# A change to a kernel

A Trainium2 kernel in raw Bass. Each change is traced through the code before it is run; then its result is given, and at the end why.

## The inputs

From the reference program:

~~~python
D_MODEL = 1024
BATCH = 1
SEQ = 256
DEPTH = 1
GRID_W = 64
CTX_LEN = 256
HEAD_DIM = 128
N_Q_HEADS = 8
N_KV_HEADS = 2
Q_PER_KV = N_Q_HEADS // N_KV_HEADS
Q_BLOCK = 128
ROPE_THETA = 10000.0
GLA_HEADS = 4
GLA_DK = D_MODEL // (2 * GLA_HEADS)
GLA_DV = D_MODEL // GLA_HEADS
GLA_GATE_RANK = 16
GLA_GATE_NORM = 16.0
GLA_CHUNK = 64
D_FF = 4 * D_MODEL
EPS = 1e-6
IN_SIZES = (
    N_KV_HEADS * HEAD_DIM,
    N_KV_HEADS * HEAD_DIM,
    GLA_HEADS * GLA_DK,
    GLA_HEADS * GLA_DV,
    GLA_GATE_RANK,
    GLA_GATE_RANK,
    N_Q_HEADS * HEAD_DIM,
    GLA_HEADS * GLA_DK,
    GLA_HEADS * GLA_DV,
    D_MODEL,
    D_MODEL,
)
N_CTX_GROUPS = 6
D_IN = int(sum(IN_SIZES))
IN_OFFSETS = tuple(int(o) for o in np.cumsum(IN_SIZES)[:-1])
CTX_COLS = int(sum(IN_SIZES[:N_CTX_GROUPS]))
N_MIXERS = 2
MLSTM_HEADS = 4
MLSTM_DK = 128
MLSTM_DV = D_MODEL // MLSTM_HEADS
MLSTM_CHUNK = 128
QK_WIDTH = MLSTM_HEADS * MLSTM_DK
V_WIDTH = MLSTM_HEADS * MLSTM_DV
PLE_DIM = 256
def setup_inputs(seed=0):
    out = dict(first_inputs(seed))
    for name, value in second_inputs(seed + 1).items():
        if name != "x":
            out[name + "_2"] = value
    return out
def setup_inputs(seed=0):
    import zlib
    import numpy as np
    out = dict(_drawn_inputs(seed))
    spreads = {}
    factors = {'norm1': 8.0,
     'q_norm': 39.29,
     'k_norm': 37.984,
     'b_gk_fwd': 8.0,
     'w_gk_bwd': 2.804,
     'b_gk_bwd': 8.0,
     'gla_norm': 22.524,
     'norm2': 17.589,
     'norm_ple_2': 200.0,
     'ple_gate_b_2': 200.0,
     'norm_mix_2': 44.96,
     'norm_mlp_2': 8.0,
     'mlstm_head_norm_2': 64.0,
     'p_2': 8.0,
     'mlstm_b_gates_2': 4.643,
     'ple_w_2': 8.0,
     'ple_gate_w_2': 8.0}
    for name, (base, spread) in spreads.items():
        noise = np.random.default_rng([zlib.crc32(name.encode()), seed]).standard_normal(out[name].shape)
        drawn = base * np.exp(spread * noise) if base else spread * noise
        out[name] = jnp.asarray(drawn.astype(out[name].dtype))
    for name, factor in factors.items():
        out[name] = (out[name] * factor).astype(out[name].dtype)
    return out
~~~

## The kernel

This version passes the check below. Parts that the changes do not touch are left out, as marked.

~~~python
from contextlib import ExitStack
import concourse.bass as bass
from concourse import mybir
import numpy as np
F32 = mybir.dt.float32
F32R = mybir.dt.float32r
U8 = mybir.dt.uint8
I32 = mybir.dt.int32
NO_SIGN = 0x7FFFFFFF
ALU = mybir.AluOpType
ACT = mybir.ActivationFunctionType
AX = mybir.AxisListType.X
P = 128
D = 1024
KC = D // P
T = 256
TT = T // P
NC = 512
RAW = 4
EPS = 1e-6
HD = 128
# ... lines 22 to 24 left out
RANK = 16
# ... lines 26 to 30 left out
AK, GK, GV, LR, AQ, GQ, GO, GA, GG = 0, 512, 1024, 2048, 2080, 3104, 3616, 4640, 5664
C_N1, C_N2, C_MIX, C_MLP, C_PLE, C_GLA, C_HEAD, C_ADA = [KC * i for i in range(8)]
N_COLS = C_ADA + 48
MIXER1 = ["gq", "gk", "kv", "gv0", "gv1", "aq0", "aq1", "ga0", "go0", "go1", "ga1", "wba0", "wba1", "gg0", "gg1",
# ... lines 35 to 37 left out
FOUR_TILES = ("gv0", "gv1", "kv")
FEATURE_MAJOR = ("gq", "mq", "mk")
# ... lines 40 to 49 left out
SPLIT_AT = {n: i for i, n in enumerate(SPLIT)}
SUNIT_AT = {n: sum(UNITS_OF[m] for m in SPLIT[:i]) for i, n in enumerate(SPLIT)}
EARLY_UNITS = 16
RING = (1, 4, 5, 6, 7, 8, 0)
def group_kinds(n):
    if n.startswith("ada"):
        return [("fin", 0)]
    if n == "lr":
        return [("lr", 0)]
    if n == "gk":
# ... lines 60 to 71 left out
LATER = ("evac", "round", "cut", "att", "level", "gate", "log_decay", "decay", "gout", "gevac", "merge", "gstate", "mhead",
         "mgates")
def pieces(n, g):
    if n in ("gk", "gq") and group_kinds(n)[g][0] == "b":
        return 8
    return 4 if group_kinds(n)[g][0] in ("a", "b") else 1
class Plan:
    def __init__(self, steps):
        self.steps, self.sums = steps, []
    def split(self, name):
        n = UNITS_OF[name]
        return [s for j in range(n + 1) for s in (("round", name, j), ("cut", name, j - 1))
                if 0 <= s[2] < n]
    def group(self, n, g):
        return [("mm", n, g, q) for q in range(pieces(n, g))]
    def woven(self, n, side=(), ada=None):
        parts = [(g, q) for g in range(len(group_kinds(n))) for q in range(pieces(n, g))]
        rounds, cuts, sums = (((0, 3, 6, 9), (1, 4, 7, 10), ()) if len(parts) == 16 else
                              ((0, 2, 3, 5), (1, 3, 4, 6), ()) if ada is None else
                              ((0, 1, 2, 3), (1, 2, 3, 4), (4, 5, 6, 7)))
        after = SPLIT[SPLIT_AT[n] + 1]
        done = 0
        for i, (g, q) in enumerate(parts):
            self.steps.append(("mm", n, g, q))
            if i in rounds:
                self.steps.append(("round", after, rounds.index(i)))
            upto = (i + 1) * len(side) // len(parts)
            for s in side[done:upto]:
                self.steps += s if isinstance(s, list) else [s] if s else []
            done = upto
            if i in cuts:
                self.steps.append(("cut", after, cuts.index(i)))
            if i in sums:
                self.steps.append(("ada", ada, sums.index(i)))
            if q == pieces(n, g) - 1:
                self.steps.append(("evac", n, g))
                if g == 0:
                    for m in self.sums:
                        self.steps += [("mm", m, 0, 0), ("evac", m, 0)]
                    self.sums = []
        if ada is not None:
            self.sums = [f"ada{ada}"]
    def tile(self, n, between=(), last=False):
        groups = len(group_kinds(n))
        for g in range(groups):
            self.steps += self.group(n, g)
            late, units = [("evac", n, g)], []
            if g == groups - 1:
                units = [] if last else self.split(SPLIT[SPLIT_AT[n] + 2])
            steps = between[g] if g < len(between) else []
            if late[0] in steps:
                late = late[1:]
            i = steps.index(("units",)) if ("units",) in steps else None
            if i is not None:
                steps, units = steps[:i] + units + steps[i + 1:], []
            late += units
            for i, step in enumerate(steps):
                if step[0] not in LATER:
                    while late and late[0][0] == "evac":
                        self.steps.append(late.pop(0))
                self.steps.append(step)
                if late:
                    kind = late[0][0]
                    self.steps.append(late.pop(0))
                    if kind == "round" and late and late[0][0] == "cut":
                        self.steps.append(late.pop(0))
            self.steps += late
def level_steps():
    out = []
    for s in range(N_ITEMS + 3):
        h, e = s // PER_HEAD, s % PER_HEAD
        if e == 0 and h < GH:
            out.append(("decay", h))
        out.append(("level", s))
        if e == 2 and h + 1 < GH:
            out.append(("gate", h + 1))
        if e == 5 and h + 1 < GH:
            out.append(("log_decay", h + 1))
        if e == 0 and h > 0:
            out.append(("keep", h - 1))
        if e == 2 and h > 0:
            out.append(("queries", h - 1))
    return out
def out_steps():
    m = lambda h, i: ("merge", "gla", h, i)
    out = [("gout", 0), ("gevac", 0), m(0, 1), m(0, 2)]
    for h in range(1, GH):
        out += [("gout", h), ("gevac", h), m(h - 1, 3), m(h, 1), m(h - 1, 4), m(h, 2)]
    return out + [m(GH - 1, 3), m(GH - 1, 4)]
def p_cuts(n):
    return [s for j in range(5) for s in (("round", n, j), ("cut", n, j - 1)) if 0 <= s[2] < 4]
def mixer1_plan():
    strip = lambda *units: [("strip", u) for u in units]
    mm = lambda n, g, q, b: [("mm", n, g, 2 * q + b)]
# ... lines 166 to 189 stand in the diff
    a, b, c = (round(parts * i) for i in (2, 4, 6))
    p.woven("kv", lv[:a])
    p.woven("gv0", lv[a:b])
    p.woven("gv1", lv[b:c])
    k, q = ([("rope", x, i) for i in range(5)] for x in "kq")
    p.woven("aq0", lv[c:] + [k[0], k[1]])
    gs = [("gstate", j) for j in range(6)]
    p.woven("aq1", [gs[0], k[2], gs[1], k[3], gs[2], k[4], gs[3], q[0]])
    p.woven("ga0", [gs[4], q[1], gs[5], None, q[2], ("qkturn", 0), q[3]])
    p.woven("go0", [None, att[0], ("qkturn", 1), att[1], None] + att[2:6], ada=7)
    p.woven("go1", att[6:14], ada=8)
    out = out_steps()
    p.woven("ga1", att[14:] + [("gosilu",), ("sigmoid", "ga0"), ("explog",), ("gomul",)], ada=9)
    p.woven("wba0", out[:9], ada=4)
    p.woven("wba1", [("sigmoid", "ga1"), ("explog",)] + out[9:18], ada=5)
    p.woven("gg0", out[18:] + [("merge", "gla", h, 5) for h in range(2)])
    p.woven("gg1", [("merge", "gla", h, 5) for h in range(2, 4)] + [("sigmoid", "gg0")], ada=10)
    p.sums = []
    p.steps += [("sigmoid", "gg1"), ("explog",)]
    y = [("yturn", i) for i in range(4)]
    p.woven("wbg0", [None] * 6 + [y[0]] + [None])
    p.woven("wbg1", [("pload",), y[1]] + [None] * 3 + [y[2]] + [None] * 2)
    p.woven("wo0", [None, y[3], ("pcut", 0)] + [None] * 5)
    p.woven("wo1", [None, ("pcut", 1)] + [None] * 6)
    p.steps += [("mm", "pw", g, 0) for g in range(3)]
    return p.steps
def mixer2_plan():
    last = lambda j, t: ("last", "a", j, t)
    p = Plan([("round", "mq", 0), ("cut", "mq", 0), ("round", "mq", 1), ("cut", "mq", 1), ("round", "mq", 2),
              ("round", "mq", 3), last(0, 0), last(0, 1), last(1, 0), ("turn", "n3", (0, 1)), ("added", "a", 1, 0),
              last(1, 1), ("cut", "mq", 2)])
# ... lines 221 to 224 left out
    p.steps += [("mm", "mq", 0, 0), ("mm", "mq", 0, 1), ("turn", "n3", (2, 3)), ("cut", "mq", 3), ("round", "mk", 0), ("mm", "mq", 1, 0),
                ("mm", "mq", 1, 1), ("norm", "n3"), ("round", "mk", 1), ("cut", "mk", 0), ("mm", "mq", 0, 2),
                ("cut", "mk", 1), ("mm", "mq", 0, 3), ("evac", "mq", 0), gates(0), ("mm", "mq", 1, 2), ("round", "mk", 2),
                ("cut", "mk", 2), ("round", "mk", 3), ("cut", "mk", 3), gates("t"), ("mm", "mq", 1, 3), ("evac", "mq", 1)]
# ... lines 229 to 235 left out
    half = lambda i: [("round", e, i), ("cut", e, i)]
    p.steps += [("mm", o, 0, 0), ("mnorm", 1), half(0)[0], ("mm", o, 1, 0), ("sigmoid", "mo1"), half(0)[1],
                ("explog",), m[2][2], m[3][2], half(1)[0], ("mm", o, 0, 1), ("mm", o, 1, 1), half(1)[1],
                ("mm", e, 0, 0), m[2][3], m[2][4], ("mm", e, 1, 0), m[3][3], m[3][4], m[2][5], ("mm", e, 0, 1), m[3][5],
                ("mm", e, 1, 1)]
    p.steps += half(2) + half(3)
    p.steps += [("mm", o, 0, 2), ("mm", o, 0, 3), ("evac", o, 0), ("mm", o, 1, 2), ("mm", o, 1, 3), ("evac", o, 1),
                ("round", "bu0", 0), ("cut", "bu0", 0), ("round", "bu0", 1), ("mm", e, 0, 2), ("mm", e, 0, 3),
                ("evac", e, 0), ("turn", "n4", (0, 1)), ("cut", "bu0", 1), ("mm", e, 1, 2), ("mm", e, 1, 3), ("evac", e, 1)]
    return p.steps
def tail_plan():
    cuts = lambda n, js: [(kind, n, j) for j in js for kind in ("round", "cut")]
    p = Plan([("last", "b", 0, 0), ("last", "b", 0, 1)] + cuts("pg0", (2, 3))
             + [("last", "b", 1, 0), ("turn", "n5", (0, 1)), ("last", "b", 1, 1)] + cuts("pg1", (0, 1))
             + [("mm", "pg0", 0, 0), ("mm", "pg0", 0, 1), ("turn", "n5", (2, 3)), ("mm", "pg1", 0, 0), ("mm", "pg1", 0, 1),
                *cuts("pg1", (2, 3)), ("norm", "n5")]
             + [("mm", "pg0", 0, 2), ("mm", "pg0", 0, 3), ("evac", "pg0", 0), ("square", 0),
                ("mm", "pg1", 0, 2), ("mm", "pg1", 0, 3), ("evac", "pg1", 0), ("square", 1)])
    p.steps += p.group("pg0", 1) + [("evac", "pg0", 1), ("final", 0), ("gated", 2), ("square", 2)]
    p.steps += p.group("pg1", 1) + [("evac", "pg1", 1), ("final", 1)]
    return p.steps
PLAN1, PLAN2, PLAN3 = mixer1_plan(), mixer2_plan(), tail_plan()
ORDER = [s[1:3] for s in PLAN1 + [("mm", "pw", 3, 0), ("mm", "ada10", 0, 0)] + PLAN2 + PLAN3 if s[0] == "mm" and s[3] == 0]
GROUP_AT = {k: i for i, k in enumerate(ORDER)}
# ... lines 260 to 265 left out
ADA_ORDER = [s[1] for s in PLAN1 if s[0] == "ada" and s[2] == 0] + [11]
CUTS1 = [("pw", s[1]) if s[0] == "pcut" else (s[1] if s[0] == "cut" else f"ada{s[1]}", s[2])
         for s in PLAN1 if s[0] in ("cut", "ada", "pcut")]
# ... lines 269 to 271 left out
UNIT = {u: i for i, u in enumerate(CUTS)}
_first = [s[1:] for s in PLAN1 if s[0] == "round"][0:8]
HI_AT = {(n, j): _first.index((n, j)) if n in ("gk", "gq") else SUNIT_AT[n] + j for n in SPLIT for j in range(UNITS_OF[n])}
UNIT_AT = {n: UNIT[n, 0] for n, j in CUTS}
N_UNITS = len(CUTS)
TURNS = ["n0", "n1", "n2", "n3", "n4", "n5"]
TURN_AT = {n: i for i, n in enumerate(TURNS)}
SHIFTED = ("n0", "n1", "n2")
BLOCKS = [(n, b) for n in ("n0", "n1") for b in range(4)]
BLOCKS += [(n, b) for n in TURNS[2:] for b in range(4)]
BLOCK_AT = {k: i for i, k in enumerate(BLOCKS)}
# ... lines 283 to 288 left out
STAT_AT = {n: i for i, n in enumerate(["n0", "n1", "k", "q"] + HEADS_OF["gla"] + ["n2", "n3", "mix0", "mix1"]
# ... lines 290 to 292 left out
SQ_AT = {n: i for i, n in enumerate(["n0", "n1", "n2", "n3", "n4", "n5"])}
LAST_GROUP = ("pg1", 1)
RES_AT = {"n2": 0, "n3": 4, "n4": 8, "n5": 12, "out": 16}
PIECES = [(t, j) for j in range(2) for t in range(TT)]
OUT_PIECES = [(t, j) for t in range(TT) for j in range(2)]
OUT_HALVES = [(0, NC)], [(0, NC)], [(0, NC)], [(0, NC // 2), (NC // 2, NC)]
QK_BLOCKS = (tuple(zip(range(4), (7, 6, 4, 5))), ((4, 7), (5, 6)))
SCALED_LATER = ("n3", "n4", "n5")
# ... lines 301 to 303 left out
def build(nc, a, out):
    with ExitStack() as ctx:
        def sb(name, shape, dt=F32):
            return ctx.enter_context(nc.sbuf_tensor(name, shape, dt))
        def sem(name):
            return ctx.enter_context(nc.semaphore(name))
# ... lines 310 to 319 left out
        res = sb("res", [P, TT, D])
# ... lines 321 to 323 left out
        mods = sb("mods", [P, 48, 2])
# ... lines 325 to 328 left out
        stat = sb("stat", [P, 8, 16])
# ... lines 330 to 334 left out
        psum = [ctx.enter_context(nc.psum_tensor(f"bank{i}", [P, NC], F32)) for i in range(8)]
# ... lines 336 to 342 left out
        ctx_in = tiles2(10)
        junk = slots(9)
# ... lines 345 to 349 left out
        kv = slots(7, 2).rearrange("p (t n) -> p t n", t=4)
# ... lines 351 to 363 left out
        gx_s = [res[:, :, :].rearrange("p t n -> p (t n)")[:, h * 512:(h + 1) * 512].rearrange("p (b i) -> p b i", b=4)
# ... lines 365 to 440 left out
        x_in, ctx_loaded = ([sem(f"{n}{t}") for t in range(TT)] for n in ("x_in", "ctx_loaded"))
# ... lines 442 to 452 left out
        sq_act, var_ready, guess_ready = sem("sq_act"), sem("var_ready"), sem("guess_ready")
# ... lines 454 to 488 left out
        block = ctx.enter_context(nc.Block())
        def wait_cut(eng, u):
            eng.wait_ge(unit_cut, u + 1)
        def wait_block(eng, name, b):
            e, count = Y_AT[name, b]
            eng.wait_ge(turn_y_act if e else turn_y_dve, count)
        def gain_shift(name):
            return {"n0": (gains[:, 0], mods[:, 0:KC, 0]), "n1": (gains[:, 1], mods[:, 0:KC, 1]),
                    "n2": (gains[:, 2], mods[:, 24:32, 0])}[name]
        def wait_landed(eng, round_, slot):
            eng.wait_ge(raw_in[slot], 16 * round_ + 16)
        def wait_used(eng, n):
            if n[1] == "u":
                eng.wait_ge(hid_done, UP0[n[0]] + 2 * int(n[2:]) + 2)
            elif n[1] == "d":
                eng.wait_ge(down_done, (FF_STEPS - 1) * "ab".index(n[0]) + int(n[2:]) + 1)
            else:
                last = len(group_kinds(n)) - 1
                eng.wait_ge(group_done, GROUP_AT[n, last] + 1)
        @block.sync
        def _(sp):
            stream = a["stream"]
            tokens = lambda name: a[name].rearrange("a (t p) n -> p (a t) n", p=P)
            def early(p):
                if p >= len(RING):
                    sp.wait_ge(strips_done, p - len(RING) + 1)
                sp.dma_start(early_unit(p), a["early"][p]).then_inc(ada_in[p], 16)
            def unit(u):
# ... lines 517 to 522 stand in the diff
                early(p)
            for u in range(3):
                unit(u)
            for p in range(4, 8):
                early(p)
            unit(3)
# ... lines 529 to 541 stand in the diff
            with sp.Fori(0, rounds) as i:
                for s in range(RAW):
                    wait_cut(sp, RAW * i + (first - RAW + s))
                    sp.dma_start(raw[:, s], stream[RAW * i + (first + s)]).then_inc(raw_in[s], 16)
            for u in range(first + rounds * RAW, N_UNITS):
                wait_cut(sp, u - RAW)
                sp.dma_start(raw[:, u % RAW], stream[u]).then_inc(raw_in[u % RAW], 16)
            for t in range(TT):
                sp.wait_ge(out_dve, t + 1)
                sp.dma_start(out[0, t * P:(t + 1) * P, 0:NC], x_out[:, t, 0:NC]).then_inc(stored, 16)
            sp.wait_ge(stored, 32 * TT)
        @block.gpsimd
        def _(pool):
            def cuts(tiles):
                for n in tiles:
                    if CUTS[UNIT_AT[n] - 1][0] not in POOL_CUTS:
                        wait_cut(pool, UNIT_AT[n] - 1)
                    for j in range(UNITS_OF[n]):
                        u, at = UNIT_AT[n] + j, slice(2 * j, 2 * j + 2)
                        pool.wait_ge(hi_done, HI_AT[n, j] + 1)
                        pool.tensor_tensor(w_lo[:, SPLIT_AT[n] % 2, at], raw[:, u % RAW],
                                           w_hi[:, SPLIT_AT[n] % 2, at].bitcast(F32), ALU.subtract).then_inc(unit_cut, 1)
            wait_cut(pool, UNIT["gk", 3])
            pool.wait_ge(strips_done, EARLY_UNITS)
            pool.dma_start(consts[:, 1:6], a["consts"][:, 1:6]).then_inc(params_in, 16)
            for target, name in ((small[:, 0:384], "small"), (wgk, "wgk"), (rope[:, :, :, :], "rope"),
                                 (mask_in, "lvl_mask"), (lr_x[4 * RANK:4 * RANK + 1, :], "ones_row")):
# ... lines 569 to 575 left out
            pool.dma_start(res[:, :, :], a["x"].rearrange("a (t p) n -> p (a t) n", p=P)).then_inc(x_again, 16)
            pool.dma_start(p_in, a["p_t"]).then_inc(p_loaded, 16)
            cuts(POOL_CUTS)
            pool.wait_ge(res_ready, RES_AT["n4"] + 4)
# ... lines 580 to 583 left out
            pool.wait_ge(res_ready, RES_AT["out"] + 2)
            pool.tensor_tensor(x_out[:, 0, NC:D], res[:, 0, NC:D], fin_row[:, NC:D], ALU.mult).then_inc(x_gained, 1)
# ... lines 586 to 592 left out
        def _(pe):
            def product(o, w, x, x_cols, n_cols, start, stop, feature_major=False, shared=False):
# ... lines 595 to 597 left out
                for m, (xs, ws) in enumerate(pairs):
# ... lines 599 to 602 left out
            def keep_awake(bank, n, columns=NC):
                moving = consts[:, 0:4, :].rearrange("p m n -> p (m n)")[:, 0:columns]
                for _ in range(n):
                    pe.matmul(bank[:, 0:columns], ident, moving, start=True, stop=True)
# ... lines 607 to 614 left out
            def mm(n, g, q):
# ... lines 616 to 618 left out
                if n in ("pg0", "pg1") and q == 0:
                    pe.wait_ge(res_ready, RES_AT["n5"] + 1 + PIECES.index((i % 4 // 2, i % 2)))
# ... lines 621 to 623 left out
                if n == "gk" and g == 2 and q in (0, 2):
                    pe.wait_ge(turn_done, BLOCK_AT["n1", 1 + q] + 1)
                if g == 0 and q == 0:
                    if n == "wba0":
                        pe.wait_ge(ot_lo, QH)
                    if n in ("lr", "pw"):
                        pe.wait_ge(small_lo_done, 2 if n == "lr" else 3)
                base = T if n in RIGHT_HALF else 0
                def wait_chunks(k):
                    if n in ("wbg0", "wmo0"):
                        pe.wait_ge(head_lo, k // 2 + (1 if n == "wbg0" else 1 + GH))
                    if n == "gk":
                        pe.wait_ge(turn_done, BLOCK_AT["n0", k // 2] + 1)
# ... lines 637 to 647 left out
                elif kind == "lr":
# ... lines 649 to 653 left out
                elif kind == "p":
                    t, j = which
                    wait_cut(pe, UNIT[n, j])
                    for k in range(2):
                        w = (pw_w[0][j][:, 2 * k:2 * k + 2], pw_w[1][j][:, 2 * k:2 * k + 2])
                        x = [v[:, k, t * P:(t + 1) * P] for v in p_cut]
                        for m, (xs, ws) in enumerate(((x[1], w[0]), (x[0], w[0]), (x[0], w[1]))):
# ... lines 661 to 679 left out
                elif n in ("gk", "gq", "mq"):
# ... lines 681 to 698 left out
            def turn(name, quarters=range(4)):
                i = TURN_AT[name]
                source = res if name in SCALED_LATER else x_norm2 if name == "n2" else x_norm
                if name == "n3" and quarters[0] == 0:
                    pe.wait_ge(relu_done, UP0["b"])
                for b in quarters:
                    t, half = b % TT, b // TT
                    keep_awake(psum[3 if name == "n1" else 7], AWAKE.get((name, b), 0))
                    if name in SCALED_LATER:
                        pe.wait_ge(res_ready, RES_AT[name] + b + 1)
# ... lines 709 to 712 left out
                    if name == "n1":
# ... lines 714 to 721 left out
                    for k in range(4):
                        c = (4 * half + k) * P
                        last = pe.transpose(psum[4 + b][:, k * P:(k + 1) * P], source[:, t, c:c + P], ident)
                    last.then_inc(turned, 1)
                keep_awake(psum[3 if name == "n1" else 0], AWAKE.get((name, "end", quarters[-1]), 0))
# ... lines 727 to 733 left out
            def qk_turn(part):
# ... lines 735 to 737 left out
                for n, bank in QK_BLOCKS[part]:
                    if n >= 4:
                        pe.wait_ge(qkt_act, n - 3)
                    for m in range(4):
                        if n < 2:
                            source = kv[:, m, n * HD:(n + 1) * HD]
                        else:
                            h, t = 2 * (n - 2) + m // 2, m % 2
                            source = q_in[:, t, h * HD:(h + 1) * HD]
                        last = pe.transpose(psum[bank][:, m * P:(m + 1) * P], source, ident)
                    last.then_inc(qkt_done, 1)
            def attention(i):
# ... lines 750 to 761 left out
                if 0 <= j < N_ATT:
# ... lines 763 to 767 left out
                    for c in range(4):
                        last = pe.matmul(psum[7][:, t * P:(t + 1) * P], kv[:, c, c0:c0 + HD], prob_t[:, c, :],
# ... lines 770 to 815 left out
            def gla_gate(h):
                if h == 0:
                    pe.wait_ge(evac_act, EVAC["lr", 0][1])
# ... lines 819 to 824 left out
            def gla_level(s):
# ... lines 826 to 829 left out
                if n == 0:
                    pe.wait_ge(evac_act, EVAC["gq", 1][1])
# ... lines 832 to 879 left out
            def first_up(tag, name):
                ts, i = SPLIT_AT[tag + "u0"] % 2, TURN_AT[name]
                if tag == "a":
                    turn(name, (0, 1))
                    mm("pw", 3, 0)
                    turn(name, (2, 3))
                    mm("ada10", 0, 0)
                for half in range(2):
                    pe.wait_ge(turn_done, 4 * i + 2 + 2 * half)
                    for g in range(2):
# ... lines 890 to 900 left out
                        elif g == 0 and tag == "b":
                            turn(name, (2, 3))
# ... lines 903 to 994 left out
            def m_head(part, h):
# ... lines 996 to 1015 left out
                elif part == "c":
# ... lines 1017 to 1025 left out
                    for (d, t), parts in terms.items():
                        c0, o = (0, 0) if t == 0 else (P, DV + 1)
                        for n, (j, c) in enumerate(parts):
# ... lines 1029 to 1032 left out
                    for (d, t), parts in terms.items():
                        if t == 0:
                            continue
                        for n, (j, c) in enumerate(parts):
# ... lines 1037 to 1039 left out
            def strip(p):
                part, unit = p % 4, early_unit(p).rearrange("p (k n) -> p k n", k=4)
                half = slice(T * (part % 2), T * (part % 2) + T)
                if p == 0:
                    pe.wait_ge(silu_ready, 1)
                if part == 0 and p > 0:
                    pe.wait_ge(row_out, p // 4)
                pe.wait_ge(ada_in[p], 16)
                for k in range(4):
                    last = pe.matmul(psum[6][32 * k:32 * k + 32, half], silu_m[:, 4 * (part // 2) + k, :], unit[:, k, :],
                                     start=(part == 0), stop=(part >= 2), skip_group_check=True)
                last.then_inc(strips_done, 1)
            def flip(q):
# ... lines 1053 to 1062 left out
            def columns(q):
# ... lines 1064 to 1070 left out
            for step in PLAN1 + [("mlp", "a")] + PLAN2 + [("mlp", "b")] + PLAN3:
                kind = step[0]
                if kind == "mm":
                    mm(*step[1:])
                elif kind == "strip":
                    strip(step[1])
                elif kind == "flip":
                    flip(step[1])
                elif kind == "columns":
                    columns(step[1])
                elif kind == "turn":
                    turn(*step[1:])
# ... lines 1083 to 1092 left out
                elif kind == "gate":
# ... lines 1094 to 1107 left out
        def _(act):
            chained = [0]
            def chain(ins):
                chained[0] += 1
                ins.then_inc(act_chain, 1)
                act.wait_ge(act_chain, chained[0])
# ... lines 1114 to 1129 left out
            def evac(n, g):
                kind, which = group_kinds(n)[g]
                e, _ = EVAC[n, g]
                if n in ("pg0", "pg1"):
                    i = OUT_PIECES.index((which, int(n[2])))
                    for p, (lo, hi) in enumerate(OUT_HALVES[i]):
# ... lines 1136 to 1150 left out
                elif kind == "lr":
                    o, i = lr_x[0:4 * RANK, :], bank[0:4 * RANK, :]
                elif n == "gk" and kind == "a":
                    o = gk_ctx[:, which - 2, :]
                elif n in ("gk", "gq", "mq", "mk"):
                    o = {"gk": gk_x, "gq": gq_x, "mq": mq_t, "mk": mk_t}[n][:, 2 * which:2 * which + 2, :]
                    i = pair_view
                    scale = QK_SCALE if n == "gq" else 1.0
                elif n in ("gv0", "gv1"):
                    if (n, g) == ("gv0", 0):
                        act.wait_ge(masks_ready, 1)
                    o = gv[:, which, int(n[2]) * NC:(int(n[2]) + 1) * NC]
                elif n == "kv":
                    o = kv[:, which, :]
                elif n in ("ga0", "ga1", "gg0", "gg1"):
                    if n == "gg0" and which == 0:
                        act.wait_ge(gomul_done, 1)
                    if n == "ga0" and which == 0:
                        act.wait_ge(gs_kd, GH)
                    o = gate_of(n)[:, which, :]
                elif n == "pw":
                    t, j = which
                    o = pw_out[:, t, j * NC:(j + 1) * NC]
                else:
                    target = {"aq": q_in, "go": go_x, "mo": mo}.get(n[:2])
                    if n[0] == "m":
                        act.wait_ge(mr_ready, 1)
                        scale = stat[:, 2, which:which + 1]
                    if n[:2] == "mv":
                        h = 2 * int(n[2])
                        o, i = mv[:, which, h:h + 2, 0:DV], bank[:, :].rearrange("p (h e) -> p h e", h=2)
# ... lines 1182 to 1201 stand in the diff
                chain(act.activation(stat[:, 3, s], stat[:, 5, s], ACT.Ln))
                act.activation(stat[:, 6, s], stat[:, 3, s], ACT.Exp, scale=-0.5).then_inc(guess_ready, 1)
            def square_out(i, p=0):
                t, j = OUT_PIECES[i]
                if i == 0:
                    act.wait_ge(var_ready, STAT_AT["n5"] + 1)
                lo, hi = OUT_HALVES[i][p]
                act.wait_ge(res_ready, RES_AT["out"] + i + p + 1)
                c = 2 * t + j + p
                act.activation(junk[:, i % 2 * NC + lo:i % 2 * NC + hi], res[:, t, j * NC + lo:j * NC + hi],
                               ACT.Square, scale=1.0 / 32.0, accum_out=stat[:, 4, c:c + 1]).then_inc(sq_out, 1)
            def rows_out(t):
                act.wait_ge(out_scale, t + 1)
                if t == 0:
                    act.wait_ge(x_gained, 1)
                act.activation(x_out[:, t, NC:D], x_out[:, t, NC:D], ACT.Copy,
                               scale=stat[:, 6, t:t + 1]).then_inc(out_act, 1)
                act.wait_ge(out_act, t + 1)
                act.dma_start(out[0, t * P:(t + 1) * P, NC:D], x_out[:, t, NC:D]).then_inc(stored, 16)
            def turn(name, quarters=range(4)):
                i, y = TURN_AT[name], turn_y
                half = T if name == "n1" else 0
                for b in quarters:
                    if name in SHIFTED and b % 2 == 0:
                        gain, shift = gain_shift(name)
                        act.wait_ge(turned, 4 * i + b + 2)
                        if name == "n1":
                            act.wait_ge(turn_done, BLOCK_AT["n0", b + 1] + 1)
                        act.wait_ge(gain_ready, {"n1": 8, "n2": 9}[name])
# ... lines 1231 to 1356 left out
            def mlp(tag, name):
                if tag == "b":
                    for j in (2, 3):
                        split_unit("bu0", j)
                    turn(name, (2, 3))
                square_sum(name, res)
                guess(name, TT)
                if name not in SCALED_LATER:
                    for g in range(2):
                        evac("pw", g)
                    turn(name)
                    for g in range(2, 4):
                        evac("pw", g)
                    evac("ada10", 0)
# ... lines 1371 to 1384 left out
                    act.activation(rows[:, 1, NC:2 * NC], psum[4][:, :], ACT.Copy).then_inc(gt_ready, 1)
                if tag == "b":
                    for j in (0, 1):
                        split_unit("pg0", j)
            def m_gates(part):
                if part == 0:
                    act.wait_ge(mg_mm, 1)
                    act.activation(mg_x, psum[4][0:32, 0:T], ACT.Copy).then_inc(mg_rows, 1)
                elif part == "t":
                    act.wait_ge(mg_raw, 1)
                    log1p_exp(mg_l, mg_g, mg_ln, 0)
                elif part == 3:
                    act.wait_ge(mg_max, 1)
                    hi_part(mg_cut[0], mg_t[:, 1, :].rearrange("p (d t) -> p d t", d=2)).then_inc(mg_hi, 1)
                    act.wait_ge(mg_md, 1)
                    act.activation(mg[:, 9, :], mg[:, 8, :], ACT.Exp, scale=-1.0).then_inc(mg_em, 1)
            def m_head(part, h):
                if part == "a":
                    act.wait_ge(mh_arg, h + 1)
                    act.activation(m_d, m_d, ACT.Exp, scale=-1.0).then_inc(mh_exp, 1)
            act.dma_start(silu_c[:, :, :], a["cc"]).then_inc(cc_in, 16)
            act.dma_start(consts[:, 0], a["consts"][:, 0]).then_inc(first_in, 16)
            act.dma_start(cols[:, :], a["cols"]).then_inc(first_in, 16)
            for step in PLAN1 + [("mlp", "a")] + PLAN2 + [("mlp", "b")] + PLAN3:
                kind = step[0]
                if kind == "evac":
                    evac(step[1], step[2])
# ... lines 1412 to 1419 stand in the diff
                    exp_ln_set()
                elif kind == "row":
                    q = step[1]
                    act.wait_ge(strips_done, 4 * q + 4)
                    act.activation(ada_row[:, q * NC:(q + 1) * NC], psum[6][:, :], ACT.Copy).then_inc(row_out, 1)
                elif kind == "raise":
                    q = step[1]
                    gain, shift = gain_shift("n0")
                    act.wait_ge(turned, q + 1)
                    act.wait_ge(gain_ready, 2 * q + 1)
                    act.activation(turn_y[:, q].rearrange("p k t -> p (k t)")[:, T:2 * T], psum[5][:, 0:T],
                                   ACT.Identity, scale=gain[:, 2 * q + 1:2 * q + 2],
                                   bias=shift[:, 2 * q + 1:2 * q + 2]).then_inc(turn_y_act, 1)
                    act.wait_ge(turn_y_act, q + 1)
                    act.wait_ge(turn_y_dve, q + 1)
                    hi_part(act_hi[:, 2 * q:2 * q + 2, 0:T], turn_y[:, q].rearrange("p (c h) t -> p c (h t)", c=2)).then_inc(turn_hi, 1)
                elif kind == "prepare":
                    act.wait_ge(params_in, 16 * N_PARAMS)
                    hi_part(lr_w[:, :, 0:32], small[:, 0:256].rearrange("p (k n) -> p k n", k=KC)).then_inc(small_hi_done, 1)
                    hi_part(mg_w[:, :, 0:16], small[:, 256:384].rearrange("p (k n) -> p k n", k=KC)).then_inc(small_hi_done, 1)
                    hi_part(pick_r[0:GH, :], ident[0:GH, 0:GH]).then_inc(pick_ready, 1)
                elif kind == "pload":
                    act.wait_ge(p_loaded, 16)
                    act.wait_ge(small_lo_done, 2)
                    hi_part(small_hi[:, 0:512], p_in).then_inc(small_hi_done, 1)
                elif kind == "pcut":
# ... lines 1446 to 1449 left out
                elif kind == "turn":
                    turn(*step[1:])
# ... lines 1452 to 1486 left out
                elif kind == "gate":
# ... lines 1488 to 1513 left out
        def _(dve):
            chained = [0]
            def chain(ins):
                chained[0] += 1
                ins.then_inc(dve_chain, 1)
                dve.wait_ge(dve_chain, chained[0])
# ... lines 1520 to 1533 left out
            def ada(tile, j):
                n, i = f"ada{tile}", ADA_ORDER.index(tile)
                u = UNIT[n, j]
                if j == 0 and i >= 1:
                    dve.wait_ge(group_done, GROUP_AT[f"ada{ADA_ORDER[i - 1]}", 0] + 1)
                wait_landed(dve, u // RAW, u % RAW)
                for k in range(2):
                    w, c = raw[:, u % RAW, k, :], silu_c[:, 2 * j + k, 0:1]
                    if j == 0 and k == 0:
                        chain(dve.tensor_scalar(ada_sum, w, c, None, ALU.mult))
                        continue
# ... lines 1545 to 1574 left out
            def norm_sums(name, source):
                dve.wait_ge(sq_act, SQ_AT[name] + 1)
# ... lines 1577 to 1579 left out
            def norm(name, source):
                if name == "n1":
                    dve.wait_ge(turned, 4)
                    for t in range(TT):
                        dve.wait_ge(ctx_loaded[t], 16)
                norm_sums(name, source)
# ... lines 1586 to 1591 left out
                for t in range(TT):
                    dve.tensor_scalar(x_norm[:, t, :], source[:, t, :], stat[:, 6, t:t + 1], None,
                                      ALU.mult).then_inc(norm_ready, 1)
            def norm_quarter(b):
                t, half = b % TT, slice(b // TT * NC, (b // TT + 1) * NC)
                dve.tensor_scalar(x_norm2[:, t, half], res[:, t, half], stat[:, 6, t:t + 1], None,
                                  ALU.mult).then_inc(norm_ready, 1)
            def turn(name, quarters=range(4)):
                i, y = TURN_AT[name], turn_y
                half = T if name == "n1" else 0
# ... lines 1602 to 1611 left out
                for b in quarters:
                    if name in SHIFTED and b % 2 == 1:
                        continue
                    dve.wait_ge(turned, 4 * i + b + 1)
                    if name == "n1":
                        dve.wait_ge(turn_done, BLOCK_AT["n0", b] + 1)
# ... lines 1618 to 1639 left out
            def evac(n, g):
# ... lines 1641 to 1647 left out
                if kind == "fin":
                    c, s = 4 * int(n[3:]), stat[:, 7, 0:4]
                    chain(dve.tensor_reduce(s, bank[:, :].rearrange("p (b k) -> p b k", b=4), AX, ALU.add))
                    dve.tensor_tensor(mods[:, c:c + 4, 0], s, cols[:, C_ADA + c:C_ADA + c + 4],
                                      ALU.add).then_inc(evac_dve, 1)
                elif n[:3] == "wba":
                    dve.wait_ge(sig_ready, SIGMOIDS.index("ga" + n[3]) + 1)
                    gate = ga_half[int(n[3])][:, which, :]
                    dve.tensor_tensor(gate, bank[:, :], gate, ALU.mult).then_inc(evac_dve, 1)
# ... lines 1657 to 1671 left out
                elif n[:3] == "wmo":
                    half = slice(int(n[3]) * NC, (int(n[3]) + 1) * NC)
                    dve.tensor_tensor(res[:, which, half], res[:, which, half], bank[:, :],
                                      ALU.add).then_inc(evac_dve, 1)
                    dve.wait_ge(evac_dve, count)
                    dve.tensor_copy(stat[:, 7, 14:15], res[:, which, half][:, 0:1]).then_inc(res_ready, 1)
                else:
                    j = int(n[2])
                    half, i = slice(j * NC, (j + 1) * NC), OUT_PIECES.index((which, j))
# ... lines 1681 to 1683 left out
                    for p, (lo, hi) in enumerate(OUT_HALVES[i]):
                        source = bank[:, lo:hi]
                        if (n, g) == LAST_GROUP:
                            dve.wait_ge(group_done, GROUP_AT[n, g] + 1 + p)
                            source = last_bank(p)[:, 0:hi - lo]
                        dve.scalar_tensor_tensor(out=e_[:, lo:hi], in0=source, scalar=stat[:, 6, which:which + 1],
# ... lines 1690 to 1693 left out
            def gated(i, p=0):
                t, j = OUT_PIECES[i]
# ... lines 1696 to 1700 left out
                if i == 3:
                    dve.wait_ge(res_ready, RES_AT["out"] + i + p + 1)
                    chain(dve.tensor_tensor(x_out[:, t, part], res[:, t, part], fin_row[:, part], ALU.mult))
            def add_res(t, half, x):
                dve.tensor_tensor(res[:, t, half], res[:, t, half], x, ALU.add).then_inc(res_ready, 1)
            def rope_keys(part):
                dve.wait_ge(evac_act, EVAC["kv", 3][1])
                heads = [kv[:, t, 0:KVH * HD].rearrange("p (h d) -> p h d", h=KVH) for t in range(4)]
# ... lines 1709 to 1720 left out
                for t in ((0,), (1,), (2, 3))[part - 2]:
# ... lines 1722 to 1725 left out
                    if t >= TT:
                        continue
# ... lines 1728 to 1868 left out
            def merge(name, h, part):
# ... lines 1870 to 1874 left out
                elif part == 2:
# ... lines 1876 to 1879 left out
                    gate, first = {"gla": (go_x, 0), "mix": (mo, 2 * h)}[name]
# ... lines 1881 to 1883 left out
                    for t in range(TT):
                        r = stat[:, 6, first + t:first + t + 1]
                        ins = dve.scalar_tensor_tensor(out=x[:, t, :], in0=x[:, t, :], scalar=r,
                                                       in1=gate[:, t, h * DV:(h + 1) * DV], op0=ALU.mult, op1=ALU.mult)
# ... lines 1888 to 1918 left out
            def mlp(tag, name):
                if tag == "a":
                    dve.scalar_tensor_tensor(out=gains[:, 2], in0=mods[:, 32:40, 0], scalar=1.0,
                                             in1=cols[:, C_N2:C_N2 + KC], op0=ALU.add, op1=ALU.mult).then_inc(gain_ready, 1)
                    dve.wait_ge(gain_ready, 9)
                if name in SCALED_LATER:
                    split_unit("bu0", 2)
                    split_unit("bu0", 3)
                    turn(name, (2, 3))
                    norm_sums(name, res)
                    chain(dve.tensor_tensor(stat[:, 2, 0:TT], stat[:, 6, 0:TT], stat[:, 6, 0:TT], ALU.mult))
                else:
                    norm(name, res)
                    turn(name, (0, 1))
                    turn(name, (2, 3))
# ... lines 1934 to 1941 left out
                if tag == "a":
                    for j in range(4):
                        ada(11, j)
# ... lines 1945 to 1949 left out
            def last_down(tag, j, t):
# ... lines 1951 to 1956 left out
                else:
                    dve.scalar_tensor_tensor(out=res[:, t, half], in0=psum[2 * t + j][:, :],
                                             scalar=stat[:, 2, t:t + 1], in1=res[:, t, half], op0=ALU.mult,
                                             op1=ALU.add).then_inc(res_ready, 1)
            def final_scale(t):
# ... lines 1962 to 1973 left out
                dve.scalar_tensor_tensor(out=x_out[:, t, 0:NC], in0=res[:, t, 0:NC], scalar=y, in1=fin_row[:, 0:NC],
# ... lines 1975 to 2061 left out
            for step in PLAN1 + [("mlp", "a")] + PLAN2 + [("mlp", "b")] + PLAN3:
                kind = step[0]
                if kind == "evac":
                    evac(step[1], step[2])
                elif kind == "cut":
                    split_unit(step[1], step[2])
                elif kind == "ada":
                    ada(step[1], step[2])
                elif kind == "norm":
                    if step[1] == "n0":
                        for t in range(TT):
                            dve.wait_ge(x_in[t], 16)
                    norm(step[1], ctx_in if step[1] == "n1" else res)
                    if step[1] == "n3":
                        mixer_scales()
                elif kind == "early":
# ... lines 2078 to 2082 left out
                elif kind == "prepare":
# ... lines 2084 to 2092 left out
                elif kind == "mods":
# ... lines 2094 to 2102 left out
                    dve.tensor_tensor(mods[:, 0:16, :].rearrange("p (a c) v -> p a c v", a=2)[:, :, at, :], sums,
                                      bias.unsqueeze(3).broadcast_to([P, 2, 2, 2]), ALU.add).then_inc(mods_ready, 1)
                    dve.wait_ge(mods_ready, q + 1)
                    for v in range(2):
                        dve.scalar_tensor_tensor(out=gains[:, v, at], in0=mods[:, KC + 2 * q:KC + 2 * q + 2, v],
# ... lines 2108 to 2110 left out
                elif kind == "raise":
                    q = step[1]
                    gain, shift = gain_shift("n0")
# ... lines 2114 to 2116 left out
                elif kind == "lower":
# ... lines 2118 to 2129 left out
                elif kind == "turn":
                    turn(*step[1:])
# ... lines 2132 to 2157 left out
                elif kind == "log_decay":
# ... lines 2159 to 2176 left out
def shape_constants():
# ... lines 2178 to 2180 left out
    for n, s in enumerate(LEVELS[1:]):
# ... lines 2182 to 2192 left out
def laid_out(inp):
    w_in, m_in = inp["w_in"][0], inp["mlstm_w_in_2"][0]
    def tile(w, rows, columns):
        w = w[rows:rows + D, columns:columns + NC]
# ... lines 2197 to 2200 left out
    single = {"gk": (w_in, GK), "gq": (w_in, GQ), "kv": (w_in, AK), "mq": (m_in, 0), "mk": (m_in, 512)}
    several = {"gv": (w_in, GV), "aq": (w_in, AQ), "go": (w_in, GO), "ga": (w_in, GA), "gg": (w_in, GG),
               "ada": (inp["w_ada"][0], 0), "wba": (inp["w_br_attn"][0], 0), "wbg": (inp["w_br_gla"][0], 0),
# ... lines 2204 to 2208 left out
    for n in [f"ada{i}" for i in range(12)] + SPLIT + ["pw"]:
# ... lines 2210 to 2213 left out
        elif n in single:
            parts[n] = tile(single[n][0], 0, single[n][1])
        elif stem in down:
# ... lines 2217 to 2220 left out
    early = []
    for q in range(4):
        for rows in (0, NC):
            for c in (T * q, D + T * q):
                w = inp["w_ada"][0][rows:rows + NC, c:c + T].reshape(4, P, T).transpose(1, 0, 2)
                early.append(w.reshape(P, 4 * T))
    def columns(v):
        return v.reshape(-1, P).T
    gla_norm = np.tile(inp["gla_norm"][0], GH)
    cols = np.concatenate([columns(v) for v in (
        inp["norm1"][0], inp["norm2"][0], inp["norm_mix_2"][0], inp["norm_mlp_2"][0],
        inp["norm_ple_2"][0], gla_norm, inp["mlstm_head_norm_2"][0], inp["b_ada"][0])], 1)
    cc = np.stack([columns(inp["c"][0]), columns(inp["c_ctx"])], 2)
    lr = w_in[:, LR:LR + 2 * RANK].reshape(KC, P, 2 * RANK).transpose(1, 0, 2).reshape(P, -1)
# ... lines 2235 to 2240 left out
    out = {"stream": np.stack(units), "early": np.stack(early), "cols": cols, "cc": cc, "small": np.concatenate([lr, mg], 1), "wgk": wgk,
           "b_rows": b_ada[list(GT_TILES)], "x": inp["x"], "ctx": inp["ctx"], "q_norm": inp["q_norm"][0],
# ... lines 2243 to 2249 left out
    data = laid_out({n: np.asarray(v) for n, v in inputs.items()}) | shape_constants()
# ... lines 2251 to 2256 left out
~~~

## The check

Each version is built for the chip and then run in the instruction-level simulator with its race detector on. The run must end, and the outputs must be finite and agree with the reference within bounds. A version can fail by a data race, a semaphore race, a deadlock, NaN or inf, wrong values, a read of memory that it has not written, or a refusal by the build. The simulator fills memory that was never written with NaN and refuses most reads of bytes that still belong to an earlier tile.

## Change 1, to the kernel above

~~~diff
--- before.py
+++ after.py
@@ -166,24 +166,25 @@
     both = lambda n, g, q: mm(n, g, q, 0) + mm(n, g, q, 1)
     cut = lambda n, j: [("round", n, j), ("cut", n, j)]
     bring = lambda q: [("row", q), ("columns", q), ("mods", q)]
-    p = Plan([("early",), ("norm", "n0")] + strip(0, 1, 2, 3) + [("flip", 0)] + bring(0) + [("raise", 0)]
-             + cut("gk", 0) + [("lower", 0)] + cut("gq", 0)
+    p = Plan([("early",), ("norm", "n0")] + strip(0, 1, 2, 3) + [("flip", 0)] + bring(0) + [("round", "gk", 0), ("raise", 0),
+              ("cut", "gk", 0), ("lower", 0)] + cut("gq", 0)
              + both("gk", 0, 0) + strip(4, 5) + [("flip", 1)] + both("gk", 1, 0) + strip(6, 7) + cut("gk", 1)
              + [("row", 1)] + mm("gq", 0, 0, 0) + [("columns", 1), ("mods", 1), ("raise", 1), ("lower", 1)]
              + mm("gq", 0, 0, 1) + both("gq", 1, 0) + cut("gq", 1))
     p.steps += (both("gk", 0, 1) + strip(8, 9) + [("flip", 2)] + both("gk", 1, 1) + strip(10, 11) + cut("gk", 2)
                 + [("row", 2)] + mm("gq", 0, 1, 0) + [("columns", 2), ("mods", 2), ("raise", 2), ("lower", 2)]
                 + mm("gq", 0, 1, 1) + both("gq", 1, 1) + cut("gq", 2))
-    p.steps += (both("gk", 0, 2) + strip(12, 13) + [("flip", 3)] + both("gk", 1, 2) + strip(14) + cut("gk", 3)
-                + mm("gq", 0, 2, 0) + strip(15) + [("row", 3)] + mm("gq", 0, 2, 1)
-                + [("columns", 3), ("mods", 3), ("raise", 3), ("lower", 3)] + both("gq", 1, 2) + cut("gq", 3))
-    p.steps += ([("norm", "n1")] + both("gk", 0, 3) + [("evac", "gk", 0)] + both("gk", 1, 3) + [("evac", "gk", 1)]
-                + [("turn", "n1", (0, 1))] + both("gq", 0, 3) + [("evac", "gq", 0)] + [("turn", "n1", (2, 3))]
-                + both("gq", 1, 3) + [("evac", "gq", 1)])
-    p.steps += p.group("gk", 2) + [("evac", "gk", 2), ("prepare",), ("mm", "lr", 0, 0), ("evac", "lr", 0)] + cut("kv", 0)
-    for q, side in enumerate(([], [("gate", 0)], [], [("log_decay", 0)])):
-        p.steps += [("mm", "gk", 3, q)] + side + (cut("kv", q + 1) if q < 3 else [])
-    p.steps += [("evac", "gk", 3)] + [("ada", 6, j) for j in range(4)]
+    p.steps += (both("gk", 0, 2) + [("squares", "n1", 0)] + strip(12, 13) + [("flip", 3)] + both("gk", 1, 2) + cut("gk", 3)
+                + [("squares", "n1", 1)] + strip(14) + mm("gq", 0, 2, 0) + [("norm", "n1")] + strip(15) + [("row", 3)]
+                + mm("gq", 0, 2, 1) + [("columns", 3), ("mods", 3), ("raise", 3), ("lower", 3)] + both("gq", 1, 2)
+                + cut("gq", 3))
+    p.steps += (both("gk", 0, 3) + [("evac", "gk", 0), ("turn", "n1", (0, 1))] + both("gk", 1, 3) + [("evac", "gk", 1)]
+                + [("turn", "n1", (2, 3))] + both("gq", 0, 3) + [("evac", "gq", 0)] + both("gq", 1, 3) + [("evac", "gq", 1)])
+    sides = [[], [("prepare",)], cut("kv", 0), [("evac", "gk", 2)] + cut("kv", 1), [("evac", "lr", 0)] + cut("kv", 2),
+             [("gate", 0)] + cut("kv", 3), [("ada", 6, 0)], [("log_decay", 0), ("ada", 6, 1)], [("evac", "gk", 3)]]
+    for step, side in zip(p.group("gk", 2) + [("mm", "lr", 0, 0)] + p.group("gk", 3), sides):
+        p.steps += [step] + side
+    p.steps += [("ada", 6, j) for j in (2, 3)]
     p.sums = ["ada6"]
     lv, att = level_steps(), [("att", i) for i in range(N_ATT + 3)]
     parts = len(lv) / 7
@@ -517,6 +518,8 @@
                 if u >= RAW:
                     wait_cut(sp, u - RAW)
                 sp.dma_start(raw[:, u % RAW], stream[u]).then_inc(raw_in[u % RAW], 16)
+            def context(t):
+                sp.dma_start(ctx_in[:, t, :], tokens("ctx")[:, t]).then_inc(ctx_loaded[t], 16)
             for t in range(TT):
                 sp.dma_start(res[:, t, :], tokens("x")[:, t]).then_inc(x_in[t], 16)
             for p in range(4):
@@ -529,13 +532,12 @@
             unit(4)
             for p in range(8, 12):
                 early(p)
+            context(0)
             unit(5)
             unit(6)
+            context(1)
             for p in range(12, 16):
                 early(p)
-                if p % 2 == 0:
-                    t = p // 2 % 2
-                    sp.dma_start(ctx_in[:, t, :], tokens("ctx")[:, t]).then_inc(ctx_loaded[t], 16)
             unit(7)
             first = 2 * RAW
             rounds = (N_UNITS - first) // RAW
@@ -1182,20 +1184,26 @@
                     else:
                         o = target[:, which, int(n[2]) * NC:(int(n[2]) + 1) * NC]
                 act.activation(o, i, ACT.Copy, scale=scale).then_inc(evac_act, 1)
-            def square_sum(name, source):
+            def square_sum(name, source, tiles=range(TT)):
                 i = SQ_AT[name]
                 if i > 0:
                     act.wait_ge(var_ready, STAT_AT[name])
-                for n, (t, j) in enumerate(PIECES if name in RES_AT else OUT_PIECES):
-                    if name not in RES_AT:
+                for n, (t, j) in enumerate(PIECES):
+                    if t not in tiles:
+                        continue
+                    if name not in RES_AT and j == 0:
                         act.wait_ge((ctx_loaded if name == "n1" else x_in)[t], 16)
                     if name in RES_AT:
                         act.wait_ge(res_ready, RES_AT[name] + n + 1)
-                    ins = act.activation(junk[:, n % 2 * NC:(n % 2 + 1) * NC], source[:, t, j * NC:(j + 1) * NC],
+                    b = j if len(tiles) == 1 else n % 2
+                    ins = act.activation(junk[:, b * NC:(b + 1) * NC], source[:, t, j * NC:(j + 1) * NC],
                                          ACT.Square, accum_out=stat[:, 4, 2 * t + j:2 * t + j + 1])
-                    if n == 1:
+                    if n == 1 and len(tiles) == TT:
                         chain(ins)
-                ins.then_inc(sq_act, 1)
+                if tiles[-1] == 0:
+                    chain(ins)
+                else:
+                    ins.then_inc(sq_act, 1)
             def guess(name, n, at=0):
                 s = slice(at, at + n)
                 act.wait_ge(var_ready, STAT_AT[name] + 1)
@@ -1412,8 +1420,14 @@
                 elif kind == "round":
                     split_unit(step[1], step[2])
                 elif kind == "norm":
-                    square_sum(step[1], ctx_in if step[1] == "n1" else res)
+                    if step[1] == "n0":
+                        square_sum("n0", res, (0,))
+                        square_sum("n0", res, (1,))
+                    elif step[1] != "n1":
+                        square_sum(step[1], res)
                     guess(step[1], TT)
+                elif kind == "squares":
+                    square_sum("n1", ctx_in, (step[2],))
                 elif kind == "early":
                     act.wait_ge(cc_in, 16)
                     act.activation(silu_e[:, :, :], silu_c[:, :, :], ACT.Sigmoid).then_inc(silu_sig, 1)
~~~

### Trace

1. Hunks in order.
 - `mixer1_plan`: `("round","gk",0)` moves before `("raise",0)`. The n1 square sums become two `squares` steps, and `norm n1` moves ahead of `row 3`. The n1 turns move before `gk 1 3` and `gq 0 3`. `prepare`, the kv cuts, `evac`s, `gate` and `ada 6` are woven into gk groups 2 and 3.
 - Sync queue: `context(0)` goes before `unit(5)` and `context(1)` after `unit(6)`. It touches `ctx_in` and `ctx_loaded`.
 - `square_sum`: gains a `tiles` argument; touches `junk`, `stat[:,4]`, `act_chain`, `sq_act`.
 - Scalar dispatch: n0 is called per tile, n1 through `squares`, then `guess`.

2. First plan line. The scalar queue now runs round gk 0, then raise 0. Raise waits `turned`≥1 and `gain_ready`≥1. Round needs raw unit 0, sent after early units 0..3 with no wait on raise. On the vector queue the order stays mods, raise, cut, lower. The order of rounds, which fixes `_first`, stays gk0, gq0, and so on. No cycle arises.

3. Loads. Early units use `RING = (1,4,5,6,7,8,0)`, `junk` is slot 9 and `ctx_in` is `tiles2(10)`, so the ring does not touch the context tiles. `context(0)` follows `early(11)`, which waits `strips_done`≥5; formerly the first context load followed `early(12)`, which waits for 6. Could a load be stuck behind something needing it? `unit(5)` waits cut 1 and `unit(6)` waits cut 2 (gk 1), both before the first `squares`. `early(12)` then waits 6 strips and `early(15)` waits 9, all met before strips 12 and 15. There is no loop.

4. `square_sum` by hand. `PIECES` is (0,0),(1,0),(0,1),(1,1).
 - `tiles=(0,)`: n=0 and n=2 run, b=0 and 1, stat columns 0 and 1. `ctx_loaded[0]` is awaited at j=0. `tiles[-1]==0`, so the last instruction is chained.
 - `tiles=(1,)`: n=1 and n=3 run, b=0 and 1, columns 2 and 3, and the last increments `sq_act`.
 - Full range: `len(tiles)==TT` keeps the chain at n=1, b=n%2, and `range(TT)[-1]` is 1, so `sq_act` rises.
 Thus `sq_act` is 1 after n0 and 2 after n1, matching `SQ_AT[name] + 1`. Does reuse of `junk` half 0 by tile 1 race with tile 0? The chain sits on tile 0's second activation; the scalar queue is strict FIFO by the Trainium skill's PSUM page, so the first activation is covered too. Across n0 and n1, `var_ready`≥1 orders the overwrite of `stat[:,4]` and `junk` after the n0 sums.

5. `norm n1` placed early. The vector queue waits `turned`≥4, both `ctx_loaded`, then `sq_act`≥2. It overwrites `x_norm`, which n0's transposes read, so the fourth `turned` is what protects it. Which step supplies it? If it were `columns 3`, a cycle would appear: columns needs `row_out`, row 3 follows the scalar `guess`, and `guess` needs the vector sums that wait on `turned`. The bodies of `flip` and `columns` are left out. The printed `mods` sums and `row` name columns as the turning of `ada_row`, while `flip` is placed after `norm n0` and before each row, which fits the x blocks raised from `psum[5]`. `flip 3` stands before `norm n1` on the PE and needs none of the later steps. On that reading the wait is met, and `stat[:,6]` is also free, since all four n0 flips follow the n0 scaling.

6. Turns of n1. PE order: gk 0 3, transposes to banks 4 and 5, gk 1 3, transposes to 6 and 7, gq 0 3, gq 1 3. Bank 6 held the strips; gk 0 3 needs all of n0 turned, so row 3, raise 3 and lower 3 are past. The scalar queue runs evac gk 0, turn (0,1), evac gk 1, turn (2,3), evac gq 0, evac gq 1, the same order as the PE. Scalar turn b=0 waits `turned`≥6 and n0 block 1; b=2 waits 8 and n0 block 3. The n1 outputs go to `half = T`, while the n0 products still pending read columns 0:T.

7. `keep_awake` for n1 writes bank 3 with `start=True`. Could it now destroy an open group? gk 1 is newly open at the first turn; before the change gq 0 and gq 1 were open there. The bank table and `AWAKE` are left out. Numbering the groups by `ORDER` gives gk0, gk1, gq0, gq1 → 0..3, so bank 3 would be gq 1, open in both versions; the passing run is then consistent only with zero counts. A mapping giving bank 3 to gk 1 remains an unseen risk.

8. The zip. gk group 2 is kind "a" (`gk_ctx` evac), 4 pieces; plus lr and 4 pieces of gk 3 makes 9, and `sides` has 9 entries. Nothing is truncated. Cut order remains kv 0..3, then ada6 0..3, so `CUTS` keeps its stream positions; group order gk2, lr, gk3 and evac order gk2, lr, gk3 also stay.

9. Could kv's rounds block the lr evac? Round kv 0 now precedes evac lr on the scalar queue, while PE `gate(0)` waits EVAC lr and stands before gk 3 q1. If kv reused gk's weight slot with a wait on gk's last group, this would deadlock. `w_hi[:, SPLIT_AT[n] % 2]` decides. `MIXER1` begins "gq", "gk", "kv", so on that order kv shares parity with gq, whose last product precedes gk 2; `woven("kv")` cuts gv0 next, into gk's slot, after gk 3. The `SPLIT` line itself is left out, but the order printed closes the suspicion.

10. `prepare` now follows gk 2 q1. lr waits `small_lo_done`≥2 from the vector prepare, which precedes it. The parameter DMAs need gk 3's cut and 16 strips, both long met. `evac gk 2` follows prepare and round kv 0 on the scalar queue; neither waits for it. `gate 0` follows evac lr, and log_decay follows gate. ada 6 0 follows kv 3's cut and reads unit 12, which reuses a slot freed by cut kv 0.

11. Forecast: no fault follows from the printed lines. The riskiest new access is the early overwrite of `x_norm` by n1, closed by `dve.wait_ge(turned, 4)`. The residual doubts are the unseen flip and bank tables, with deadlock or wrong values as the alternatives. A pass is expected.

Verdict before the run: it passes the check (chance of passing: 80 in 100).

### Result

The version passed the check. It also gave the right result on a Trainium2 chip.

## Why change 1 passed

A near version read memory that it had not written, or went out of bounds:

~~~text
RuntimeError: Attempt to read data for sbuf tensor stat (id: 25) accessed memory that's partially uninitialized
~~~

From that version to this one:

~~~diff
--- before.py
+++ after.py
@@ -1196,9 +1196,10 @@
                     if name in RES_AT:
                         act.wait_ge(res_ready, RES_AT[name] + n + 1)
-                    ins = act.activation(junk[:, n % 2 * NC:(n % 2 + 1) * NC], source[:, t, j * NC:(j + 1) * NC],
+                    b = j if len(tiles) == 1 else n % 2
+                    ins = act.activation(junk[:, b * NC:(b + 1) * NC], source[:, t, j * NC:(j + 1) * NC],
                                          ACT.Square, accum_out=stat[:, 4, 2 * t + j:2 * t + j + 1])
-                    if n == 1 or len(tiles) == 1 and j == 0:
+                    if n == 1 and len(tiles) == TT:
                         chain(ins)
-                if len(tiles) == 1 and t == 0:
+                if tiles[-1] == 0:
                     chain(ins)
                 else:
~~~

The easiest place to break was the per-tile `square_sum`. The rule comes from the code: `dve.wait_ge(sq_act, SQ_AT[name] + 1)` allows one `sq_act` increment per norm, so only tile 1's call may give it.

In `for n, (t, j) in enumerate(PIECES)` the `continue` skips the body but still assigns `t`. `PIECES` ends with (1, 1), so after the loop `t` is 1 whatever `tiles` holds. The near version's `if len(tiles) == 1 and t == 0` was therefore never true, and n0's tile 0 call also incremented `sq_act`. The vector engine's wait for 1 could then pass with only columns 0 and 1 of `stat[:,4]` written by n0. The message names `stat` as partially uninitialized; the pair is likely the n0 sums reading columns 2 and 3, though the reading lines are left out.

This version tests `tiles[-1] == 0`. Tile 0's call is chained, and tile 1's second activation raises `sq_act` to 1 for n0 and to 2 for n1. With `b = j`, a single-tile call uses both halves of `junk`, and the chain after tile 0 orders tile 1's reuse of them. `n == 1 and len(tiles) == TT` keeps the full call's chain.

The trace in hindsight. Step 4 decided it: it ran both single-tile calls, saw that `tiles[-1]` is 0 only for tile 0, and counted `sq_act` as 1 after n0 and 2 after n1, as `SQ_AT` asks. The recount agrees, also for the waits in step 3 (5, 6 and 9), the waits in step 6 (6 and 8) and the nine sides in step 8. 

Steps 5, 7 and 9 rested on left-out lines: the body of `flip`, the bank and `AWAKE` tables, and `SPLIT`. Step 7's mapping of groups to banks was a guess. The run settles the outcome of those doubts: no deadlock, and no damage to an open group that the check could see. It does not show the bank numbers themselves.

To carry over. When a loop that filters with `continue` is followed by a test choosing which call signals, check that the test uses the argument and not the loop variable, which keeps the last item's value. Then count the increments per caller against each wait.
